# A change to a kernel

A Trainium2 kernel in Tile. Each change is traced through the code before it is run; then its result is given, and at the end why.

## The inputs

From the reference program:

~~~python
D_MODEL = 1024
BATCH = 1
SEQ = 512
DEPTH = 2
DEC_BATCH = 8
DEC_SEQ = 8
PAST_LEN = 4096
PAGE_SIZE = 128
N_EVEN = (DEPTH + 1) // 2
N_ODD = DEPTH // 2
H_A = 4
DK_A = 128
DV_A = 128
W_A = H_A * DV_A
H_B = 4
W_B = D_MODEL // 2
BLK_B = W_B // H_B
LRU_C = 8.0
CONV_W = 4
D_INNER_C = 2 * D_MODEL
P_C = 64
H_C = D_INNER_C // P_C
N_C = 128
G_C = 4
HPG_C = H_C // G_C
CONV_DIM_C = D_INNER_C + 2 * G_C * N_C
IN_C = D_INNER_C + CONV_DIM_C + H_C
IN_EVEN = 2 * H_A * DK_A + 2 * W_A + 2 * W_B
D_FF = -(-8 * D_MODEL // (3 * 256)) * 256
PLE_DIM = 256
CHUNK = 64
EPS = 1e-6
F32 = jnp.float32
kernel_name = 'hgrn2_rglru_mamba2_hybrid_step'
~~~

The reference program's inputs, by name, type and shape:

~~~text
x_prompt: float32 [1, 512, 1024]
x_sample: float32 [8, 8, 1024]
state_hgrn: float32 [1, 8, 4, 128, 128]
state_lru_h: float32 [1, 8, 512]
state_lru_conv: float32 [1, 8, 3, 512]
state_ssm: float32 [1, 8, 32, 64, 128]
state_ssm_conv: float32 [1, 8, 3, 3072]
p_prompt: float32 [2, 1, 512, 256]
p_sample: float32 [2, 8, 8, 256]
g_mix: float32 [2, 1024]
g_ffn: float32 [2, 1024]
g_ple: float32 [2, 1024]
g_final: float32 [1024]
w_even_in: float32 [1, 1024, 3072]
hgrn_lb: float32 [1, 512]
hgrn_gnorm: float32 [1, 512]
lru_conv_w: float32 [1, 4, 512]
lru_conv_b: float32 [1, 512]
lru_wa: float32 [1, 4, 128, 128]
lru_ba: float32 [1, 4, 128]
lru_wx: float32 [1, 4, 128, 128]
lru_bx: float32 [1, 4, 128]
lru_lam: float32 [1, 512]
w_even_out: float32 [1, 1024, 1024]
ssm_in: float32 [1, 1024, 5152]
ssm_conv_w: float32 [1, 4, 3072]
ssm_conv_b: float32 [1, 3072]
ssm_dt_bias: float32 [1, 32]
ssm_a_log: float32 [1, 32]
ssm_d: float32 [1, 32]
ssm_gnorm: float32 [1, 2048]
ssm_out: float32 [1, 2048, 1024]
ffn_w1: float32 [2, 1024, 2816]
ffn_w3: float32 [2, 1024, 2816]
ffn_w2: float32 [2, 2816, 1024]
ple_up: float32 [2, 256, 1024]
ple_gate: float32 [2, 1024, 1024]
~~~

## The kernel

This version passes the check below. Parts that the changes do not touch are left out, as marked.

~~~python
import math
from contextlib import ExitStack
import numpy as np
import concourse.bacc as _bacc
import concourse.bass as bass
import concourse.tile as tile
from concourse import mybir
from concourse._compat import with_exitstack
from concourse.bass_utils import run_bass_kernel_spmd
F = mybir.dt.float32
R = mybir.dt.float32r
I32 = mybir.dt.int32
U8 = mybir.dt.uint8
AF = mybir.ActivationFunctionType
OP = mybir.AluOpType
P = 128
D = 1024
KD = D // P
SEQ = 512
NB = 8
LB = 8
T = SEQ + NB * LB
HF = T // 2
NCH = SEQ // P
EPS = 1e-6
DFF = 2816
NF = DFF // P
CW = 4
LRU_C = 8.0
NH = 4
TP = (CW - 1) + SEQ + NB * (CW - 1 + LB)
TC = TP - (CW - 1)
SB0 = SEQ + CW - 1
SBW = CW - 1 + LB
NG = 4
RAW, WPRE = 2, 3
UPB, UB, YB, EB, ECB, LOOK = 1, 7, 12, 1, 1, 2
OUT_AT = {4: [(0, range(0, 4))], 5: [(0, range(4, 8))], 8: [(1, range(0, 4))], 9: [(1, range(4, 8))],
          12: [(2, range(0, 3))], 13: [(2, range(3, 5))], 14: [(2, range(5, 7))], 15: [(2, range(7, 8)), (3, range(8))]}
GT = [[4 * g, 4 * g + 1, 4 * g + 2, 4 * g + 3, 16 + g, 20 + g] for g in range(NG)]
LEVELS = (64, 32, 16, 8, 4, 2, 1)
def param_table():
    names = [("g_mix", 2 * KD), ("g_ffn", 2 * KD), ("g_ple", 2 * KD), ("g_final", KD), ("lb", 4), ("gnorm", 4),
             ("lcw", 16), ("lcb", 4), ("lba", 4), ("lbx", 4), ("lam", 4), ("scw", 96), ("scb", 24), ("sgn", 16),
             ("sd", 16), ("dtb", 1), ("alog", 1), ("lh0", 4 * NB)]
    off, at = {}, 0
    for n, w in names:
        off[n] = at
        at += w
    return off, at
PAR, NPAR = param_table()
def const_table():
    names = [("ident", P), ("ones", P), ("smask", T), ("tri", P), ("tri8", 64), ("blk", NB), ("vblk", NB), ("sel", 32), ("psel", 64)]
    off, at = {}, 0
    for n, w in names:
        off[n] = at
        at += w
    return off, at
CST, NCST = const_table()
@with_exitstack
def trunk(ctx, tc, a, stop=None):
    nc = tc.nc
    V, S, G, PE = nc.vector, nc.scalar, nc.gpsimd, nc.tensor
    cp = ctx.enter_context(tc.tile_pool(name="const", bufs=1))
    wp = ctx.enter_context(tc.tile_pool(name="weights", bufs=2))
    ac = ctx.enter_context(tc.tile_pool(name="acts", bufs=16))
    tp = ctx.enter_context(tc.tile_pool(name="tmp", bufs=2))
    pm = ctx.enter_context(tc.tile_pool(name="pmm", bufs=2, space=bass.MemoryType.PSUM))
    pq = ctx.enter_context(tc.tile_pool(name="psc", bufs=2, space=bass.MemoryType.PSUM))
    cst = cp.tile([P, NCST], F, name="cst")
    par = cp.tile([P, NPAR], F, name="par")
    x = [cp.tile([P, T], F, name=f"x{k}") for k in range(KD)]
# ... lines 73 to 77 left out
    def c_(name, w, rows=P):
        return cst[:rows, CST[name]:CST[name] + w]
# ... lines 80 to 82 left out
    def pcol(name, i=0, n=1):
        return par[:, PAR[name] + i:PAR[name] + i + n]
    def v2(t):
        return t.rearrange("p (a b) -> p a b", a=2)
    def seqs(t, w):
        return t[:, SEQ:].rearrange("p (b w) -> p b w", w=w)
    def smp_in(up):
        return up[:, SB0:].rearrange("p (b w) -> p b w", w=SBW)
    def smp_out(u):
        return smp_in(u)[:, :, :LB]
    def pad_evac(up, ps, r, buf):
        smp = smp_in(up)
        G.memset(up[:, :3], 0.0)
        G.tensor_copy(smp[:, :, :3], buf.rearrange("p (b w) -> p b w", w=3))
        V.tensor_tensor(up[:, 3:3 + HF], ps[:, 0, :], r[:, :HF], op=OP.mult)
        V.tensor_tensor(up[:, 3 + HF:3 + SEQ], ps[:, 1, :SEQ - HF], r[:, HF:SEQ], op=OP.mult)
        V.tensor_tensor(smp[:, :, 3:], ps[:, 1, SEQ - HF:].rearrange("p (b w) -> p b w", w=LB), seqs(r, LB), op=OP.mult)
    def conv_state(up, out):
        G.tensor_copy(out[:, :3], up[:, SEQ:SEQ + 3])
        G.tensor_copy(out[:, 3:].rearrange("p (b w) -> p b w", w=3), smp_in(up)[:, :, SBW - 3:])
    def tmp(tag, bufs=2, w=T, dt=F):
        return tp.tile([P, w], dt, tag=tag, name=tag, bufs=bufs)
    def bank(name="s", tag="s"):
        return pq.tile([P, 512], F, tag=tag, name=name)
    def split(src, pool, tag, scale=None, n=T, bufs=None):
        hi = pool.tile([P, n], R, tag=tag + "h", name=tag + "h", bufs=bufs)
        lo = pool.tile([P, n], R, tag=tag + "l", name=tag + "l", bufs=bufs)
        if scale is None:
            S.activation(hi, src, AF.Copy)
            V.tensor_tensor(lo, src, hi.bitcast(F), op=OP.subtract)
        else:
            S.activation(hi, src, AF.Copy, scale=scale)
            V.scalar_tensor_tensor(lo, src, scale, hi.bitcast(F), op0=OP.mult, op1=OP.subtract)
        return hi, lo
    def wraw(ap, kt):
        raw = wp.tile([P, 1024], F, tag="raw", name="wraw", bufs=RAW)[:, :kt * P]
        nc.sync.dma_start(raw, ap)
        return raw
    def wsplit(raw, kt, pool, bufs):
        hi = pool.tile([P, 1024], R, tag="whi", name="whi", bufs=bufs)[:, :kt * P]
        lo = pool.tile([P, 1024], R, tag="wlo", name="wlo", bufs=bufs)[:, :kt * P]
        S.activation(hi, raw, AF.Copy)
        V.tensor_tensor(lo, raw, hi.bitcast(F), op=OP.subtract)
        return hi, lo
    def wload(ap, kt):
        return wsplit(wraw(ap, kt), kt, wp, 2)
    def mm_half(ps, wts, acts, s, last_first=False):
        n = len(acts)
        for j, k in enumerate(reversed(range(n)) if last_first else range(n)):
            m = acts[k]
            wh, wl = wts[k // 8]
            cols = slice((k % 8) * P, (k % 8 + 1) * P)
            h, l = (t[s] if isinstance(t, tuple) else t[:, s * HF:(s + 1) * HF] for t in m)
            for i, (w, v) in enumerate(((wh, h), (wh, l), (wl, h))):
                PE.matmul(ps, w[:, cols], v, start=(j == 0 and i == 0), stop=(j == n - 1 and i == 2))
    def wtiles(ap, n):
        return [wload(ap[:, k * P:min(k + 8, n) * P], min(8, n - k)) for k in range(0, n, 8)]
    def gemm(ap, acts, by_half=True, last_first=False):
        ps = pm.tile([P, 2, 512], F, tag="mm", name="mm")
        n = len(acts)
        if not by_half:
            for k0 in range(0, n, 6):
                kt = min(6, n - k0)
                wh, wl = wload(ap[:, k0 * P:(k0 + kt) * P], kt)
                for j in range(kt):
                    k = k0 + j
                    h, l = acts[k]
                    for i, (w, m) in enumerate(((wh, h), (wh, l), (wl, h))):
                        for s in range(2):
                            PE.matmul(ps[:, s, :HF], w[:, j * P:(j + 1) * P], m[:, half(s)],
                                      start=(k == 0 and i == 0), stop=(k == n - 1 and i == 2))
            return ps[:, :, :HF]
        wts = wtiles(ap, n)
        for s in range(2):
            mm_half(ps[:, s, :HF], wts, acts, s, last_first)
        return ps[:, :, :HF]
    def chunk(c):
        return slice(c * P, (c + 1) * P) if c < NCH else slice(SEQ, T)
    def rnorm(accs, n, lo, hi, outs):
        w = hi - lo
        nch = -(-w // P)
        last = w - (nch - 1) * P
        ps = bank("ssq")
# ... lines 166 to 169 left out
        ms = tp.tile([P, nch], F, tag="ms", name="ms")
        y = tp.tile([P, nch], F, tag="ry", name="ry")
        t = tp.tile([P, nch], F, tag="rt", name="rt")
        V.tensor_scalar(ms, ps[:, :nch], 1.0 / n, EPS, op0=OP.mult, op1=OP.add)
        V.tensor_scalar(t.bitcast(I32), ms.bitcast(I32), 1, None, op0=OP.logical_shift_right)
        V.tensor_scalar(y.bitcast(I32), t.bitcast(I32), -1.0, float(0x5F3759DF), op0=OP.mult, op1=OP.add)
        for _ in range(3):
            V.scalar_tensor_tensor(t, y, -0.5, y, op0=OP.mult, op1=OP.mult)
            V.tensor_tensor(t, t, ms, op=OP.mult)
            V.scalar_tensor_tensor(y, t, 1.5, y, op0=OP.add, op1=OP.mult)
        dg = tmp("t1", 2)
        f = nch - 1
        V.tensor_tensor(dg[:, :f * P].rearrange("p (c m) -> p c m", m=P), ident[:, None, :].to_broadcast([P, f, P]),
                        y[:, :f, None].to_broadcast([P, f, P]), op=OP.mult)
        V.tensor_scalar(dg[:, f * P:w], ident[:, P - last:], y[:, f:], None, op0=OP.mult)
        for b0 in range(0, w, 512):
            b1 = min(w, b0 + 512)
            pb = bank("rbc")
            for c0 in range(b0, b1, P):
                c1 = min(w, c0 + P)
                PE.matmul(pb[:, c0 - b0:c1 - b0], ones, dg[:, c0:c1], start=True, stop=True)
            for out, sc in outs:
                S.activation(out[:, lo + b0:lo + b1], pb[:, :b1 - b0], AF.Copy, scale=sc)
    def half(s):
        return slice(s * HF, (s + 1) * HF)
    class XIn:
        def __init__(self, gname=None, gi=0, norm=True):
            self.gname, self.gi, self.norm = gname, gi, norm
            self.parts = [[[None, None], [None, None]] for _ in range(KD)]
            self.r = None
        def cut(self, s, k):
            scale = None if self.gname is None else pcol(self.gname, self.gi + k)
            hi, lo = split(x[k][:, half(s)], ac, "xa", scale=scale, n=HF)
            self.parts[k][0][s], self.parts[k][1][s] = hi, lo
        def half(self, s):
            if self.norm:
                if self.r is None:
                    self.r = tmp("rb", 2)
                acc = tp.tile([P, HF], F, tag="ach", name="ach", bufs=1)
            for k in range(KD):
                self.cut(s, k)
                if self.norm:
                    square_add(acc, x[k][:, half(s)], k == 0)
                if k % 4 == 3:
                    yield
            if self.norm:
                rnorm([acc], D, s * HF, (s + 1) * HF, [(self.r, 1.0)])
        def whole(self):
            self.r = tmp("rb", 2)
            acc = tmp("acc", 1)
            for k in range(KD):
                square_add(acc, x[k], k == 0)
                self.cut(0, k)
            rnorm([acc], D, 0, T, [(self.r, 1.0)])
            for k in range(KD):
                self.cut(1, k)
            return self
        def both(self):
            for s in range(2):
                run(self.half(s))
            return self
        @property
        def acts(self):
            return [(tuple(h), tuple(l)) for h, l in self.parts]
    def run(gen):
        for _ in gen:
            pass
    def square_add(acc, src, first):
        if first:
            S.activation(acc, src, AF.Square)
        else:
            sq = tmp("t2", 2)[:, :src.shape[-1]]
            S.activation(sq, src, AF.Square)
            V.tensor_tensor(acc, acc, sq, op=OP.add)
    def out_proj(w, acts, r=None, by_half=True, last_first=True, ms=range(KD)):
        for m in ms:
            ps = gemm(w[m], acts, by_half, last_first)
            for s in range(2):
                xh, src = x[m][:, half(s)], ps[:, s]
                if r is not None:
                    t = tmp("t1", 2)[:, :HF]
                    V.tensor_tensor(t, src, r[:, half(s)], op=OP.mult)
                    G.tensor_tensor(xh, xh, t, op=OP.add)
                else:
                    V.tensor_tensor(xh, src, xh, op=OP.add)
    def wcols(w, k0, n):
        return [w[m][:, k0 * P:(k0 + n) * P] for m in range(KD)]
    def transpose_chunks(src, dst):
        ps = bank("tr")
        for c in range(NCH):
            PE.transpose(ps[:, chunk(c)], src[:, chunk(c)], ident)
        S.activation(dst[:, :NCH, :], ps.rearrange("p (c m) -> p c m", c=NCH), AF.Copy)
        ps = bank("trs")
        PE.transpose(ps[:64, :P], src[:, SEQ:T], ident)
        S.activation(dst[:64, NCH, :], ps[:64, :P], AF.Copy)
    def even_mixer():
        xin = XIn("g_mix", 0).both()
        acts, r = xin.acts, xin.r
        w_in, w_out = a["w_ein"], a["w_eout"]
        with ExitStack() as es:
            hp = es.enter_context(tc.tile_pool(name="even", bufs=2))
            msk = hp.tile([P, 8, P], U8, tag="msk", name="msk", bufs=1)
            raw = wp.tile([P, 1024], F, tag="raw", name="mraw", bufs=RAW)
            nc.sync.dma_start(raw, a["msk"])
            V.tensor_copy(msk.rearrange("p a b -> p (a b)"), raw)
            lbt = hp.tile([P, 16], F, tag="lbt", name="lbt", bufs=1)
# ... lines 276 to 285 left out
            gn4 = hp.tile([P, NH], F, tag="gn4", name="gn4", bufs=1)
            V.tensor_scalar(gn4, pcol("gnorm", 0, NH), 0.25, None, op0=OP.mult)
            def lru_consts():
                n = 4
                t = hp.tile([P, 40], F, tag="lruc", name="lruc", bufs=1)
# ... lines 291 to 311 left out
            lcv = hp.tile([P, NH, NB * 3], F, tag="lcv", name="lcv", bufs=1)
            nc.sync.dma_start(lcv, a["lc0"])
            lco = hp.tile([P, NH, 27], F, tag="lco", name="lco", bufs=1)
            lho = hp.tile([P, NH, 9], F, tag="lho", name="lho", bufs=1)
            lw = hp.tile([P, 8, P], F, tag="lw", name="lw", bufs=1)
            nc.sync.dma_start(lw, a["w_lru"])
            def lru(i):
                ub = gemm(w_in[20 + i], acts)
                up = hp.tile([P, TP], F, tag="up", name="up", bufs=1)
                pad_evac(up, ub, r, lcv[:, i, :])
                conv_state(up, lco[:, i, :])
                ut = hp.tile([P, TP], F, tag="lu", name="lu", bufs=1)
# ... lines 324 to 328 left out
                def gate(wi, bias):
                    ps = pm.tile([P, 2, 512], F, tag="mm", name="gate")
                    for s in range(2):
                        PE.matmul(ps[:, s, :TC // 2], lw[:, wi, :], u[:, s * (TC // 2):(s + 1) * (TC // 2)],
                                  start=True, stop=True)
                    th = hp.tile([P, TC], F, tag="lt", name="lt", bufs=3)
                    S.activation(v2(th), ps[:, :, :TC // 2], AF.Tanh, bias=bias, scale=0.5)
                    return th
# ... lines 337 to 340 left out
                av = hp.tile([P, TC], F, tag="lt", name="la", bufs=3)
# ... lines 342 to 348 left out
                st = hp.tile([P, 9], F, tag="lst", name="lst", bufs=1)
# ... lines 350 to 360 left out
                yg = hp.tile([P, T], F, tag="yo", name="yo", bufs=8)
# ... lines 362 to 366 left out
            def head(h):
                fz = gemm(w_in[4 + h], acts)
                z = hp.tile([P, T], F, tag="hz", name="hz", bufs=3)
                V.tensor_tensor(v2(z), fz, v2(r), op=OP.mult)
                t1 = hp.tile([P, T], F, tag="ht", name="ht", bufs=2)
                t2 = hp.tile([P, T], F, tag="ht", name="ht2", bufs=2)
# ... lines 373 to 383 left out
                b = hp.tile([P, T], F, tag="hb", name="hb", bufs=3)
# ... lines 385 to 387 left out
                q = hp.tile([P, T], F, tag="hq", name="hq", bufs=3)
# ... lines 389 to 396 left out
                vt = hp.tile([P, 5, P], F, tag="vt", name="vt", bufs=2)
                transpose_chunks(v, vt)
                yield
                am = hp.tile([P, SEQ + 64], F, tag="am", name="am", bufs=2)
                G.memset(am, 0.0)
                def scores(lhs, rhs, li, sample):
                    ps = bank("lev")
                    for c in range(NCH):
                        PE.matmul(ps[:, chunk(c)], lhs[:, chunk(c)], rhs[:, chunk(c)], start=True, stop=True)
                    V.copy_predicated(am[:, :SEQ].rearrange("p (c m) -> p c m", c=NCH),
                                      msk[:, li:li + 1, :].to_broadcast([P, NCH, P]),
                                      ps.rearrange("p (c m) -> p c m", c=NCH))
                    if sample:
                        ps = bank("levs")
                        PE.matmul(ps[:64, :64], lhs[:, SEQ:T], rhs[:, SEQ:T], start=True, stop=True)
                        V.copy_predicated(am[:64, SEQ:], msk[:64, li, :64], ps[:64, :64])
                scores(k, q, 7, True)
                yield
                for li, m in enumerate(LEVELS):
                    w = T if m <= 4 else SEQ
                    nb = w // (2 * m)
                    def lv(t_):
                        return t_[:, :w].rearrange("p (n h m) -> p n h m", h=2, m=m)
                    d = hp.tile([P, T], F, tag="hd", name="hd", bufs=2)
                    mt = hp.tile([P, T], F, tag="hm", name="hm", bufs=2)
# ... lines 422 to 436 left out
                g = hp.tile([P, T], F, tag="yo", name="yo", bufs=8)
# ... lines 438 to 441 left out
                eb = hp.tile([P, T], F, tag="heb", name="heb", bufs=2)
                S.activation(eb, b, AF.Exp)
                G.tensor_tensor(q, q, eb, op=OP.mult)
                d = hp.tile([P, T], F, tag="hd", name="hdk", bufs=2)
# ... lines 446 to 451 left out
                kt = hp.tile([P, 5, P], F, tag="kt", name="kt", bufs=1)
# ... lines 453 to 456 left out
                for c in range(NCH):
# ... lines 458 to 462 left out
                    ns = hp.tile([P, P], F, tag="st", name="st", bufs=2)
# ... lines 464 to 470 left out
                s0 = hp.tile([P, NB, P], F, tag="s0", name="s0", bufs=2)
# ... lines 472 to 477 left out
                vb = hp.tile([64, NB, P], F, tag="vb", name="vb", bufs=1)
# ... lines 479 to 493 left out
                o = hp.tile([P, T], F, tag="ho", name="ho", bufs=1)
# ... lines 495 to 505 left out
            def split_out(os):
                parts = [[split(o[:, half(s)], ac, "xa", n=HF) for s in range(2)] for o in os]
                return [tuple(zip(*p)) for p in parts]
            def proj_b():
                acts_b = split_out(ob)
                for m in range(KD):
                    out_proj(wcols(w_out, 4, 4), acts_b, ms=[m])
                    yield
            for _ in range(3):
                next(heads[0])
            for k in range(NH + 1):
                lev = heads[k] if k < NH else iter(())
                tail = heads[k - 1] if k else iter(())
                fill = [t_ for t_ in (heads[k + 1:k + 2] + lrus[k:k + 1])]
                if k == NH:
                    nc.sync.dma_start(a["lco"], lco)
                    nc.sync.dma_start(a["lho"], lho)
                    fill = [proj_b()]
                todo = [0] * 8 if len(fill) == 1 else [1, 0, 1, 0, 1, 0, 1]
                for i in range(8):
                    if k < NH:
                        next(lev)
                    next(tail, None)
                    if todo:
                        next(fill[todo.pop(0)], None)
            out_proj(wcols(w_out, 0, 4), split_out(oa))
    def odd_mixer(xin):
        acts, r = xin.acts, xin.r
        w_in, w_out = a["w_sin"], a["w_sout"]
        with ExitStack() as es:
            hp = es.enter_context(tc.tile_pool(name="odd", bufs=2))
            kp = hp.tile([P, 137], F, tag="kp", name="kp", bufs=1)
# ... lines 538 to 543 left out
            cpads = [hp.tile([P, 2, 4, 32], F, tag=f"cpad{i}", name="cpad", bufs=1) for i in range(2)]
            for t_ in cpads:
                G.memset(t_, 0.0)
            sel = hp.tile([P, 32], R, tag="sel", name="sel", bufs=1)
            S.activation(sel, c_("sel", 32), AF.Copy)
            pd = gemm(a["w_dt"], acts)
            dt = hp.tile([P, T], F, tag="u", name="dt", bufs=UB)
            V.tensor_tensor(v2(dt), pd, v2(r), op=OP.mult)
            e = tmp("t1", 2)
            u = tmp("t1", 2)
            l = tmp("t2", 2)
            S.activation(e, dt, AF.Abs, bias=pcol("dtb"))
            S.activation(e, e, AF.Exp, scale=-1.0)
            V.tensor_scalar(u, e, 1.0, None, op0=OP.add)
            S.activation(l, u, AF.Ln)
            V.scalar_tensor_tensor(u, u, -1.0, e, op0=OP.add, op1=OP.subtract)
            V.tensor_tensor(l, l, u, op=OP.subtract)
            V.tensor_scalar(dt, dt, pcol("dtb"), 0.0, op0=OP.add, op1=OP.max)
            V.tensor_tensor(dt, dt, l, op=OP.add)
            la = tmp("t2", 2)
            V.tensor_scalar(la, dt, aneg, None, op0=OP.mult)
            cum = hp.tile([P, T], F, tag="u", name="cum", bufs=UB)
            V.tensor_tensor_scan(cum, smask, la, 0.0, op0=OP.mult, op1=OP.add)
            chl = hp.tile([P, T], R, tag="chl", name="chl", bufs=1)
            S.activation(chl, cum, AF.Copy)
            V.tensor_tensor(chl[32:64, :], cum[32:64, :], chl[32:64, :].bitcast(F), op=OP.subtract)
            wd = tmp("t2", 2)
            cp3, wp3 = (t_[:32, :SEQ].rearrange("p (c m) -> p c m", m=P) for t_ in (cum, wd))
            V.tensor_tensor(wp3, cp3[:, :, P - 1:P].to_broadcast([32, NCH, P]), cp3, op=OP.subtract)
            cs3, ws3 = (t_[:32, SEQ:].rearrange("p (c m) -> p c m", m=LB) for t_ in (cum, wd))
            V.tensor_tensor(ws3, cs3[:, :, LB - 1:LB].to_broadcast([32, NB, LB]), cs3, op=OP.subtract)
            S.activation(wd[:32, :], wd[:32, :], AF.Exp)
            tm = hp.tile([P, 3, 5, 32], F, tag="tm", name="tm", bufs=1)
            for i, (src, sc) in enumerate(((dt, 1.0), (cum, 1.0), (wd, 1.0))):
                ps = bank("tmp")
                for c in range(5):
                    cc = chunk(c)
                    n = cc.stop - cc.start
                    PE.transpose(ps[:n, c * 32:(c + 1) * 32], src[:32, cc], ident[:32, :32])
                S.activation(tm[:, i, :NCH, :], ps[:, :P].rearrange("p (c h) -> p c h", h=32), AF.Copy, scale=sc)
                S.activation(tm[:64, i, NCH, :], ps[:64, P:P + 32], AF.Copy, scale=sc)
            dtT, cuT, wT = tm[:, 0], tm[:, 1], tm[:, 2]
            pe_ = hp.tile([P, 2 * P], F, tag="dupb", name="ecp", bufs=1)[:32, :P]
            G.memset(pe_, 0.0)
            G.tensor_copy(pe_.rearrange("p (i w) -> p i w", w=32)[:, :, :16],
                          cum[:32, SEQ:].rearrange("p (i w) -> p i w", w=16))
            S.activation(pe_, pe_, AF.Exp)
            ps = bank("ect")
            PE.transpose(ps[:, :32], pe_, ident[:32, :32])
            ecT = hp.tile([P, 32], F, tag="ecT", name="ecT", bufs=1)
            S.activation(ecT, ps[:, :32], AF.Copy)
            ps = bank("el")
            for c in range(12):
                o = c * P + P - 1 if c < NCH else SEQ + (c - NCH) * LB + LB - 1
                PE.matmul(ps[:, c * 32:(c + 1) * 32], chl[:, o:o + 1].to_broadcast([P, P]), sel, start=True, stop=True)
            el = hp.tile([P, 12, 32], F, tag="el", name="el", bufs=1)
            S.activation(el, ps[:, :384].rearrange("p (c h) -> p c h", h=32), AF.Exp)
            def dup(src, rows=P, f=None, tag="dup"):
                n = 2 if f is None else 1
                tok = src[:rows, SEQ:] if f is None else src[:rows, SEQ + 32 * f:SEQ + 32 * f + 32]
                d = hp.tile([P, n * P], F, tag=tag, name="dup", bufs=1)
                V.tensor_copy(d[:rows].rearrange("p (f d t) -> p f d t", f=n, d=4),
                              tok.rearrange("p (f t) -> p f t", f=n)[:, :, None, :].to_broadcast([rows, n, 4, 32]))
                return d
            dws = hp.tile([P, 2, 32], F, tag="dws", name="dws", bufs=1)
            V.tensor_tensor(wd[:32, SEQ:], dt[:32, SEQ:], wd[:32, SEQ:], op=OP.mult)
            pd = dup(wd, 32, tag="dupb")
            ps = bank("dws")
            for f in range(2):
                PE.transpose(ps[:, f * 32:(f + 1) * 32], pd[:32, f * P:(f + 1) * P], ident[:32, :32])
            S.activation(dws, ps[:, :64].rearrange("p (f h) -> p f h", f=2), AF.Copy)
            def tile_of(tag, bufs, w=T, dt=F):
                return hp.tile([P, w], dt, tag=tag, name=tag, bufs=bufs)
            def unit_tile(dt=F):
                return hp.tile([P, T], dt, tag="u", name="u", bufs=UB)
            def box(tag, bufs, a_, w=P, dt=F):
                return hp.tile([P, a_, w], dt, tag=tag, name=tag, bufs=bufs)
            def conv_tile(i, out, scv, sco):
                ps = gemm(w_in[16 + i], acts)
                up = tile_of("up", UPB, TP)
                pad_evac(up, ps, r, scv)
                conv_state(up, sco)
                u = tile_of("cu", 1, TP)
                uc = u[:, :TC]
                V.tensor_scalar(uc, up[:, :TC], cw[:, i:i + 1], cb_[:, i:i + 1], op0=OP.mult, op1=OP.add)
                for k in range(1, CW):
                    V.scalar_tensor_tensor(uc, up[:, k:k + TC], cw[:, 24 * k + i:24 * k + i + 1], uc, op0=OP.mult, op1=OP.add)
                S.activation(up[:, :TC], uc, AF.Tanh)
                V.scalar_tensor_tensor(out[:, :SEQ], up[:, :SEQ], 1.0, u[:, :SEQ], op0=OP.add, op1=OP.mult)
                V.scalar_tensor_tensor(seqs(out, LB), smp_out(up), 1.0, smp_out(u), op0=OP.add, op1=OP.mult)
            class Group:
                pass
            def bc_conv(g):
                q = Group()
                q.g, q.ya = g, []
                q.scv = hp.tile([P, 6, 24], F, tag="scv", name="scv", bufs=2)
                nc.sync.dma_start(q.scv, a["sc0"][g])
                q.sco = hp.tile([P, 6, 27], F, tag="sco", name="sco", bufs=2)
                q.B = tile_of("bf", 1)
                conv_tile(16 + g, q.B, q.scv[:, 4, :], q.sco[:, 4, :])
                q.C = tile_of("cf", 2)
                conv_tile(20 + g, q.C, q.scv[:, 5, :], q.sco[:, 5, :])
                return q
            def prelude(q):
                g, Bf, Cf = q.g, q.B, q.C
                q.bt = box("bt", 1, NCH)
                ps = bank("tr")
                for c in range(NCH):
                    PE.transpose(ps[:, chunk(c)], Bf[:, chunk(c)], ident)
                S.activation(q.bt, ps.rearrange("p (c m) -> p c m", c=NCH), AF.Copy)
                q.gm = tile_of("gm", 1)
                ps = bank("g")
                for c in range(NCH):
                    PE.matmul(ps[:, chunk(c)], Bf[:, chunk(c)], Cf[:, chunk(c)], start=True, stop=True)
                V.tensor_tensor(q.gm[:, :SEQ].rearrange("p (c m) -> p c m", m=P), ps.rearrange("p (c m) -> p c m", m=P),
                                c_("tri", P)[:, None, :].to_broadcast([P, NCH, P]), op=OP.mult)
                ps = bank("gs")
                PE.matmul(ps[:64, :64], Bf[:, SEQ:], Cf[:, SEQ:], start=True, stop=True)
                V.tensor_tensor(q.gm[:64, SEQ:], ps[:64, :64], c_("tri8", 64, 64), op=OP.mult)
                q.cpad = cpads[g % 2]
                for j in range(2):
                    src = Cf[:, SEQ:].rearrange("p (i j l) -> p j i l", j=2, l=LB)[:, j]
                    G.tensor_copy(q.cpad[:, j, :, j * LB:(j + 1) * LB], src)
                bq = dup(Bf, tag="dupb")
                q.bm = hp.tile([P, 2, 4, P], R, tag="bm", name="bm", bufs=1)
                ps = bank("bts")
                for f in range(2):
                    PE.transpose(ps[:, f * P:(f + 1) * P], bq[:, f * P:(f + 1) * P], ident)
                br = tile_of("br", 1, 2 * P, R)
                S.activation(br, ps[:, :2 * P], AF.Copy)
                V.tensor_tensor(br[64:96], ps[64:96, :2 * P], br[64:96].bitcast(F), op=OP.subtract)
                for f in range(2):
                    G.tensor_tensor(q.bm[:, f], br.bitcast(F)[:, None, f * P:(f + 1) * P].to_broadcast([P, 4, P]),
                                    c_("blk", 4)[:, :, None].to_broadcast([P, 4, P]), op=OP.mult)
            def x_conv(q, m):
                xs = unit_tile()
                conv_tile(4 * q.g + m, xs, q.scv[:, m, :], q.sco[:, m, :])
                if m == 3:
                    nc.sync.dma_start(a["sco"][q.g], q.sco)
                return xs
            def z_gate(q, m):
                pz = gemm(w_in[4 * q.g + m], acts)
                zt = unit_tile()
                V.tensor_tensor(v2(zt), pz, v2(r), op=OP.mult)
                th = tmp("t1", 2)
                S.activation(th, zt, AF.Tanh, scale=0.5)
                V.scalar_tensor_tensor(zt, th, 1.0, zt, op0=OP.add, op1=OP.mult)
                return zt
            def scan(q, m, xs, sz):
                h0 = q.g * 8 + 2 * m
                hs = slice(h0, h0 + 2)
                u = 4 * q.g + m
                def chd(t_):
                    return t_.rearrange("p c (h q) -> p c h q", q=64)
                def hb(t3, c, rows=P):
                    n = c.stop - c.start
                    return t3[:rows, c, hs][:, :, :, None].to_broadcast([rows, n, 2, 64])
                s0 = box("s0", 2, NB)
                nc.sync.dma_start(s0, a["ss0"][u])
                pt = bank("xt").rearrange("p (c m) -> p c m", m=P)
                for c in range(NCH):
                    PE.transpose(pt[:, c, :], xs[:, chunk(c)], ident)
                xd = box("xd", 2, 5)
                V.tensor_tensor(chd(xd[:, :NCH]), chd(pt), hb(dtT, slice(0, NCH)), op=OP.mult)
                xh = box("xh", 1, NCH)
                G.tensor_tensor(chd(xh), chd(xd[:, :NCH]), hb(wT, slice(0, NCH)), op=OP.mult)
                pt = bank("xts").rearrange("p (c m) -> p c m", m=P)
                PE.transpose(pt[:64, 0, :], xs[:, SEQ:], ident)
                dx = dup(xs)
                for f in range(2):
                    PE.transpose(pt[:, 1 + f, :], dx[:, f * P:(f + 1) * P], ident)
                V.tensor_tensor(chd(xd[:64, NCH:]), chd(pt[:64, :1]), hb(dtT, slice(NCH, NCH + 1), 64), op=OP.mult)
                xf = box("xf", 1, 2)
                V.tensor_tensor(chd(xf), chd(pt[:, 1:3]), hb(dws, slice(0, 2)), op=OP.mult)
                xr = box("xr", 2, 2, P, R)
                S.activation(xr, xf, AF.Copy)
                V.tensor_tensor(xr[32:64], xf[32:64], xr[32:64].bitcast(F), op=OP.subtract)
                pd = bank("ds").rearrange("p (c m) -> p c m", m=P)
                for c in range(NCH):
# ... lines 723 to 725 left out
                for c in range(1, NCH):
                    for j in range(2):
                        o = slice(64 * j, 64 * j + 64)
                        V.scalar_tensor_tensor(st[:, c, o], st[:, c - 1, o], el[:, c, h0 + j:h0 + j + 1], pd[:, c, o],
                                               op0=OP.mult, op1=OP.add)
                nc.sync.dma_start(a["ssp"][:, h0 * 64:(h0 + 2) * 64], st[:, NCH - 1, :])
                yield
                yi = bank("yi")
                for b in range(NB):
# ... lines 735 to 737 left out
                V.tensor_tensor(chd(ys), chd(yi[:, None, :P]), ecT[:, None, hs][:, :, :, None].to_broadcast([P, 1, 2, 64]),
                                op=OP.mult)
                G.tensor_tensor(chd(s0), chd(s0), hb(el, slice(NCH, NCH + NB)), op=OP.mult)
                for f in range(2):
                    ps = bank("us").rearrange("p (j m) -> p j m", m=P)
                    for j in range(4):
                        PE.matmul(ps[:, j, :], q.bm[:, f, j, :], xr[:, f, :], start=True, stop=True)
                    V.tensor_tensor(s0[:, 4 * f:4 * f + 4], s0[:, 4 * f:4 * f + 4], ps, op=OP.add)
                nc.sync.dma_start(a["sss"][u], s0)
                es = hp.tile([64, 2, 64], F, tag="es", name="es", bufs=2)
                ps = bank("cbs")
                for j in range(2):
                    PE.matmul(ps[:64, j * 64:(j + 1) * 64], sel[:, h0 + j:h0 + j + 1].to_broadcast([P, 64]), chl[:, SEQ:],
                              start=True, stop=True)
                for j in range(2):
                    S.activation(es[:, j, :], ps[:64, j * 64:(j + 1) * 64], AF.Relu, bias=cuT[:64, NCH, h0 + j:h0 + j + 1],
# ... lines 754 to 756 left out
                E = box("E", EB, 2, SEQ)
                Ec = box("Ec", ECB, 2, SEQ - P)
                for j in range(2):
                    h = h0 + j
                    cb = bank("cb")
                    PE.matmul(cb, sel[:, h:h + 1].to_broadcast([P, P]), chl[:, :SEQ], start=True, stop=True)
                    for c in range(NCH):
                        S.activation(E[:, j, chunk(c)], cb[:, chunk(c)], AF.Relu, bias=cuT[:, c, h:h + 1], scale=-1.0)
                    S.activation(Ec[:, j, :], cb[:, P:], AF.Exp)
                S.activation(E, E, AF.Exp, scale=-1.0)
                V.tensor_tensor(E, E, q.gm[:, None, :SEQ].to_broadcast([P, 2, SEQ]), op=OP.mult)
                G.tensor_tensor(Ec, Ec, q.C[:, None, P:SEQ].to_broadcast([P, 2, SEQ - P]), op=OP.mult)
                rows = [slice(64 * j, 64 * j + 64) for j in range(2)]
                yq = bank("yq", "o")
                PE.matmul(yq[:, :64], ys[:, 0, :], c_("psel", 64), start=True, stop=False)
                for j in range(2):
                    PE.matmul(yq[rows[j], :64], xd[:64, NCH, rows[j]], es[:, j, :], start=False, stop=True)
                yp = bank("yp", "o")
                for c in range(NCH):
                    for j in range(2):
                        PE.matmul(yp[rows[j], chunk(c)], xd[:, c, rows[j]], E[:, j, chunk(c)], start=True, stop=(c == 0))
                    for j in range(2 if c else 0):
                        PE.matmul(yp[rows[j], chunk(c)], st[:, c - 1, rows[j]], Ec[:, j, chunk(c - 1)], start=False, stop=True)
                sd = pcol("sd", u)
                y = xs
                V.scalar_tensor_tensor(y[:, :SEQ], y[:, :SEQ], sd, yp, op0=OP.mult, op1=OP.add)
                V.scalar_tensor_tensor(y[:, SEQ:], y[:, SEQ:], sd, yq[:, :64], op0=OP.mult, op1=OP.add)
                G.tensor_tensor(y, y, sz, op=OP.mult)
                scale = sgh[:, u:u + 1]
                last = q.g == NG - 1
                if last:
                    q.ya.append(tuple(zip(*[split(y[:, half(s)], ac, "xa", scale=scale, n=HF) for s in range(2)])))
                else:
                    hi, lo = (hp.tile([P, T], R, tag="ya", name="ya", bufs=YB) for _ in range(2))
                    S.activation(hi, y, AF.Copy, scale=scale)
                    q.ya.append((hi, lo))
                if m == 0:
                    q.acc = tmp("acc", 1)
                    S.activation(q.acc, y, AF.Square)
                else:
                    sq = tmp("t2", 2)
                    S.activation(sq, y, AF.Square)
                    V.tensor_tensor(q.acc, q.acc, sq, op=OP.add)
                if not last:
                    V.scalar_tensor_tensor(lo, y, scale, hi.bitcast(F), op0=OP.mult, op1=OP.subtract)
            def group_norm(q):
                q.rg = tmp("rb", 2)
                rnorm([q.acc], 4 * 512, 0, T, [(q.rg, 1.0)])
            def group_out(q, ms):
                out_proj(wcols(w_out, 4 * q.g, 4), q.ya, q.rg, ms=ms)
            groups, xs, zs = {}, {}, {}
            units = 4 * NG
            def feed(u):
                if u < units and u not in xs:
                    if u % 4 == 0:
                        groups[u // 4] = bc_conv(u // 4)
                    xs[u] = x_conv(groups[u // 4], u % 4)
            def gate(u):
                if u < units:
                    zs[u] = z_gate(groups[u // 4], u % 4)
            for u in range(LOOK):
                feed(u)
            prelude(groups[0])
            gate(0)
            for u in range(units):
                q = groups[u // 4]
                if u % 4 == 0 and u:
                    prelude(q)
                sc = scan(q, u % 4, xs[u], zs[u])
                next(sc)
                if u % 4 == 0 and u:
                    group_norm(groups[u // 4 - 1])
                for _ in sc:
                    pass
                if u == units - 1:
                    group_norm(q)
                feed(u + LOOK)
                gate(u + 1)
                for g_, ms in OUT_AT.get(u, []):
                    group_out(groups[g_], ms)
    def ffn(i):
        xin = XIn("g_ffn", i * KD).whole()
        acts, r = xin.acts, xin.r
        w1, w3, w2 = a["w1"][i], a["w3"][i], a["w2"][i]
        with tc.tile_pool(name=f"ffn{i}", bufs=11) as hp:
            for part in range(2):
                hs = []
                for f in range(part * 11, part * 11 + 11):
                    p1 = gemm(w1[f], acts)
                    u = tmp("t1", 2)
                    V.tensor_tensor(v2(u), p1, v2(r), op=OP.mult)
                    s = tmp("t2", 2)
                    S.activation(s, u, AF.Silu)
                    p3 = gemm(w3[f], acts)
                    V.tensor_tensor(s, s, r, op=OP.mult)
                    V.tensor_tensor(v2(s), p3, v2(s), op=OP.mult)
                    hs.append(split(s, hp, "h"))
                out_proj(wcols(w2, part * 11, 11), hs, by_half=False)
    def ple_up(i, hp):
        pa = []
        for k in range(2):
            pt = tmp("t1", 2)
            nc.sync.dma_start(pt, a["pT"][i][:, k, :])
            pa.append(split(pt, hp, "pa", bufs=2))
        ev = [[hp.tile([P, 2, HF], F, tag="ev", name="ev", bufs=8) for _ in range(KD // 2)] for _ in range(2)]
        for m in range(KD):
            pe = gemm(a["wup"][i][m], pa)
            for s in range(2):
                S.activation(ev[s][m // 2][:, m % 2, :], pe[:, s], AF.Copy, scale=0.5)
        return ev
    def ple(i, ha, ev, after):
        with tc.tile_pool(name=f"pleb{i}", bufs=KD - WPRE) as hb:
            acts = XIn(norm=False).both().acts
            wts = []
            for m in range(KD):
                raw = wraw(a["wg"][i][m], KD)
                wts.append([wsplit(raw, KD, *((ha, WPRE) if m < WPRE else (hb, KD - WPRE)))])
            def chain(s, acc):
                r = tmp("rb", 2)
                rnorm([acc[:, :HF], acc[:, HF:]], D, s * HF, (s + 1) * HF, [(r, 1.0)])
                yield
                for m in range(KD):
                    v = ev[s][m // 2][:, m % 2, :]
                    eng = G if m % 2 else V
                    eng.tensor_tensor(v, v, r[:, half(s)], op=OP.mult)
                    xs_ = x[m][:, half(s)]
                    V.scalar_tensor_tensor(xs_, v, pcol("g_ple", i * KD + m), xs_, op0=OP.mult, op1=OP.add)
                yield from after(s)
            prev = iter(())
            for s in range(2):
                acc = tmp("acc", 1)
                for j in range(KD // 2):
                    pg = pm.tile([P, 2, 512], F, tag="mm", name="mmg")
                    for q in range(2):
                        mm_half(pg[:, q, :HF], wts[2 * j + q], acts, s)
                    th = tmp("t2", 2)
                    v = ev[s][j]
                    S.activation(v2(th), pg[:, :, :HF], AF.Tanh, scale=0.5)
                    V.scalar_tensor_tensor(v, v2(th), 1.0, v, op0=OP.add, op1=OP.mult)
                    square_add(acc, v.rearrange("p a b -> p (a b)"), j == 0)
                    next(prev, None)
                run(prev)
                prev = chain(s, acc)
            run(prev)
    def final(s):
        acc = tp.tile([P, HF], F, tag="ach", name="ach", bufs=1)
        for k in range(KD):
            square_add(acc, x[k][:, half(s)], k == 0)
        yield
        r = tmp("rb", 2)
        rnorm([acc], D, s * HF, (s + 1) * HF, [(r, 1.0)])
        yield
        for k in range(KD):
            xs_ = x[k][:, half(s)]
            V.scalar_tensor_tensor(xs_, xs_, pcol("g_final", k), r[:, half(s)], op0=OP.mult, op1=OP.mult)
            nc.sync.dma_start(a["yT"][:, k, half(s)], xs_)
    def dump():
        for k in range(KD):
            nc.sync.dma_start(a["yT"][:, k, :], x[k])
    mid = XIn("g_mix", KD)
    for i, mixer, after in ((0, even_mixer, mid.half), (1, lambda: odd_mixer(mid), final)):
# ... lines 918 to 920 left out
        with tc.tile_pool(name=f"plea{i}", bufs=WPRE) as ha:
# ... lines 922 to 928 left out
def tilew(w):
    k, m = w.shape
    return np.ascontiguousarray(w.reshape(k // P, P, m // P, P).transpose(2, 1, 0, 3)).reshape(m // P, P, k)
def fm(v):
    return np.ascontiguousarray(v.T.reshape(-1, P, v.shape[0]).transpose(1, 0, 2))
def cols(v):
    return np.asarray(v).reshape(-1, P).T
def consts():
# ... lines 937 to 951 left out
        same = i[:, None] // (2 * w) == i[None, :] // (2 * w)
        m[:, li, :] = same & (i[:, None] // w % 2 == 0) & (i[None, :] // w % 2 == 1)
    m[:, 7, :] = np.eye(P)
    return c, m.reshape(P, -1)
def pack(i):
    i = {k: np.asarray(v) for k, v in i.items()}
    cst, msk = consts()
    par = np.zeros((P, NPAR), np.float32)
    def put(name, v):
        par[:, PAR[name]:PAR[name] + v.shape[1]] = v
# ... lines 962 to 974 left out
    put("dtb", cols(np.tile(i["ssm_dt_bias"][0], 4)))
    put("alog", cols(np.tile(i["ssm_a_log"][0], 4)))
    put("lh0", i["state_lru_h"][0].reshape(NB, NH, P).transpose(2, 1, 0).reshape(P, -1))
    m = {"cst": cst, "msk": msk, "par": par}
    m["xT"] = fm(np.concatenate([i["x_prompt"][0], i["x_sample"].reshape(-1, D)]))
    m["pT"] = np.stack([fm(np.concatenate([i["p_prompt"][l, 0], i["p_sample"][l].reshape(-1, 256)])) for l in range(2)])
    m["w_ein"] = tilew(i["w_even_in"][0])
    m["w_eout"] = tilew(i["w_even_out"][0])
    m["w_lru"] = np.ascontiguousarray(np.concatenate([i["lru_wa"][0], i["lru_wx"][0]]).transpose(1, 0, 2))
    for n, s in (("w1", "ffn_w1"), ("w3", "ffn_w3"), ("w2", "ffn_w2"), ("wup", "ple_up"), ("wg", "ple_gate")):
        m[n] = np.stack([tilew(i[s][l]) for l in range(2)])
    m["hg0"] = np.ascontiguousarray(i["state_hgrn"][0].transpose(1, 2, 0, 3))
    m["lc0"] = np.ascontiguousarray(i["state_lru_conv"][0].reshape(NB, 3, NH, P).transpose(3, 2, 0, 1)).reshape(P, NH, 24)
    m["w_sin"] = tilew(i["ssm_in"][0][:, :5120])
    m["w_dt"] = tilew(np.tile(i["ssm_in"][0][:, 5120:], (1, 4)))[0]
    m["w_sout"] = tilew(i["ssm_out"][0])
    m["ss0"] = np.ascontiguousarray(i["state_ssm"][0].reshape(NB, 4 * NG, P, P).transpose(1, 3, 0, 2))
    m["sc0"] = np.ascontiguousarray(i["state_ssm_conv"][0].reshape(NB, 3, 24, P).transpose(3, 2, 0, 1)).reshape(P, 24, 24)
    m["sc0"] = np.stack([m["sc0"][:, GT[g]] for g in range(NG)])
    return m
OUTS = {"yT": (P, KD, T), "hgp": (NH, P, P), "hgs": (NH, P, NB, P), "lco": (P, NH, 27), "lho": (P, NH, 9),
        "ssp": (P, 2048), "sss": (4 * NG, P, NB, P), "sco": (NG, P, 6, 27)}
def kernel(**inputs):
    m = pack(inputs)
    nc = _bacc.Bacc("TRN2", target_bir_lowering=False, num_devices=1)
    aps = {n: nc.dram_tensor(n, v.shape, mybir.dt.from_np(v.dtype), kind="ExternalInput").ap() for n, v in m.items()}
    for n, s in OUTS.items():
        aps[n] = nc.dram_tensor(n, s, F, kind="ExternalOutput").ap()
    with tile.TileContext(nc, schedule_with_timeline_sim=True) as tc:
        trunk(tc, aps)
    o = run_bass_kernel_spmd(nc, [m], core_ids=[0]).results[0]
    y = np.ascontiguousarray(o["yT"].transpose(2, 1, 0)).reshape(T, D)
    c = np.ascontiguousarray
    hgs = c(o["hgs"].transpose(2, 0, 1, 3))[None]
    lh = c(o["lho"].transpose(2, 1, 0)).reshape(1 + NB, 512)
    lc = c(o["lco"].reshape(P, NH, 1 + NB, 3).transpose(2, 3, 1, 0)).reshape(1 + NB, 3, 512)
    ssp = c(o["ssp"].reshape(P, 32, 64).transpose(1, 2, 0))[None, None]
    sss = c(o["sss"].reshape(4 * NG, P, NB, 2, 64).transpose(2, 0, 3, 4, 1)).reshape(1, NB, 32, 64, P)
    sc = np.empty((P, 24, 27), np.float32)
    for g in range(NG):
        sc[:, GT[g]] = o["sco"][g]
    sc = c(sc.reshape(P, 24, 1 + NB, 3).transpose(2, 3, 1, 0)).reshape(1 + NB, 3, 3072)
    return (y[None, :SEQ], y[SEQ:].reshape(NB, LB, D), o["hgp"][None, None], hgs, lh[None, :1], lh[None, 1:],
            lc[None, :1], lc[None, 1:], ssp, sss, sc[None, :1], sc[None, 1:])
~~~

## The check

Each version is built for the chip and then run in the instruction-level simulator with its race detector on. The run must end, and the outputs must be finite and agree with the reference within bounds. A version can fail by a data race, a semaphore race, a deadlock, NaN or inf, wrong values, a read of memory that it has not written, or a refusal by the build. The simulator fills memory that was never written with NaN and refuses most reads of bytes that still belong to an earlier tile. Tile gives a tile its slot at its first write; tiles of one tag take their slots in the order in which the code first writes them, while other ready work may be reordered; a deadlock over slots is found when the kernel is built.

## Change 1, to the kernel above

~~~diff
--- before.py
+++ after.py
@@ -34,8 +34,9 @@
 SBW = CW - 1 + LB
 NG = 4
 RAW, WPRE = 2, 3
-UPB, UB, YB, EB, ECB, LOOK = 1, 7, 12, 1, 1, 2
-OUT_AT = {4: [(0, range(0, 4))], 5: [(0, range(4, 8))], 8: [(1, range(0, 4))], 9: [(1, range(4, 8))],
+UPB, XSB, SZB, YB, EB, ECB, LOOK, GLOOK = 1, 4, 4, 10, 1, 1, 2, 1
+PIPE = [(1, 1), (0, 2), (1, 1)]
+OUT_AT = {4: [(0, range(8))], 8: [(1, range(8))],
           12: [(2, range(0, 3))], 13: [(2, range(3, 5))], 14: [(2, range(5, 7))], 15: [(2, range(7, 8)), (3, range(8))]}
 GT = [[4 * g, 4 * g + 1, 4 * g + 2, 4 * g + 3, 16 + g, 20 + g] for g in range(NG)]
 LEVELS = (64, 32, 16, 8, 4, 2, 1)
@@ -547,7 +548,7 @@
             sel = hp.tile([P, 32], R, tag="sel", name="sel", bufs=1)
             S.activation(sel, c_("sel", 32), AF.Copy)
             pd = gemm(a["w_dt"], acts)
-            dt = hp.tile([P, T], F, tag="u", name="dt", bufs=UB)
+            dt = hp.tile([P, T], F, tag="sz", name="dt", bufs=SZB)
             V.tensor_tensor(v2(dt), pd, v2(r), op=OP.mult)
             e = tmp("t1", 2)
             u = tmp("t1", 2)
@@ -562,7 +563,7 @@
             V.tensor_tensor(dt, dt, l, op=OP.add)
             la = tmp("t2", 2)
             V.tensor_scalar(la, dt, aneg, None, op0=OP.mult)
-            cum = hp.tile([P, T], F, tag="u", name="cum", bufs=UB)
+            cum = hp.tile([P, T], F, tag="sz", name="cum", bufs=SZB)
             V.tensor_tensor_scan(cum, smask, la, 0.0, op0=OP.mult, op1=OP.add)
             chl = hp.tile([P, T], R, tag="chl", name="chl", bufs=1)
             S.activation(chl, cum, AF.Copy)
@@ -614,8 +615,6 @@
             S.activation(dws, ps[:, :64].rearrange("p (f h) -> p f h", f=2), AF.Copy)
             def tile_of(tag, bufs, w=T, dt=F):
                 return hp.tile([P, w], dt, tag=tag, name=tag, bufs=bufs)
-            def unit_tile(dt=F):
-                return hp.tile([P, T], dt, tag="u", name="u", bufs=UB)
             def box(tag, bufs, a_, w=P, dt=F):
                 return hp.tile([P, a_, w], dt, tag=tag, name=tag, bufs=bufs)
             def conv_tile(i, out, scv, sco):
@@ -676,14 +675,14 @@
                     G.tensor_tensor(q.bm[:, f], br.bitcast(F)[:, None, f * P:(f + 1) * P].to_broadcast([P, 4, P]),
                                     c_("blk", 4)[:, :, None].to_broadcast([P, 4, P]), op=OP.mult)
             def x_conv(q, m):
-                xs = unit_tile()
+                xs = tile_of("xs", XSB)
                 conv_tile(4 * q.g + m, xs, q.scv[:, m, :], q.sco[:, m, :])
                 if m == 3:
                     nc.sync.dma_start(a["sco"][q.g], q.sco)
                 return xs
             def z_gate(q, m):
                 pz = gemm(w_in[4 * q.g + m], acts)
-                zt = unit_tile()
+                zt = tile_of("sz", SZB)
                 V.tensor_tensor(v2(zt), pz, v2(r), op=OP.mult)
                 th = tmp("t1", 2)
                 S.activation(th, zt, AF.Tanh, scale=0.5)
@@ -744,6 +743,7 @@
                         PE.matmul(ps[:, j, :], q.bm[:, f, j, :], xr[:, f, :], start=True, stop=True)
                     V.tensor_tensor(s0[:, 4 * f:4 * f + 4], s0[:, 4 * f:4 * f + 4], ps, op=OP.add)
                 nc.sync.dma_start(a["sss"][u], s0)
+                yield
                 es = hp.tile([64, 2, 64], F, tag="es", name="es", bufs=2)
                 ps = bank("cbs")
                 for j in range(2):
@@ -766,6 +766,7 @@
                 S.activation(E, E, AF.Exp, scale=-1.0)
                 V.tensor_tensor(E, E, q.gm[:, None, :SEQ].to_broadcast([P, 2, SEQ]), op=OP.mult)
                 G.tensor_tensor(Ec, Ec, q.C[:, None, P:SEQ].to_broadcast([P, 2, SEQ - P]), op=OP.mult)
+                yield
                 rows = [slice(64 * j, 64 * j + 64) for j in range(2)]
                 yq = bank("yq", "o")
                 PE.matmul(yq[:, :64], ys[:, 0, :], c_("psel", 64), start=True, stop=False)
@@ -817,21 +818,26 @@
             for u in range(LOOK):
                 feed(u)
             prelude(groups[0])
-            gate(0)
+            for u in range(1 + GLOOK):
+                gate(u)
+            scans = {}
+            def step(u, n):
+                if u >= units:
+                    return
+                if u not in scans:
+                    if u % 4 == 0 and u:
+                        prelude(groups[u // 4])
+                    scans[u] = scan(groups[u // 4], u % 4, xs[u], zs[u])
+                for _ in range(n):
+                    next(scans[u], None)
+            step(0, 2)
             for u in range(units):
-                q = groups[u // 4]
-                if u % 4 == 0 and u:
-                    prelude(q)
-                sc = scan(q, u % 4, xs[u], zs[u])
-                next(sc)
-                if u % 4 == 0 and u:
-                    group_norm(groups[u // 4 - 1])
-                for _ in sc:
-                    pass
-                if u == units - 1:
-                    group_norm(q)
+                for du, n in PIPE:
+                    step(u + du, n)
+                if u % 4 == 3:
+                    group_norm(groups[u // 4])
                 feed(u + LOOK)
-                gate(u + 1)
+                gate(u + 1 + GLOOK)
                 for g_, ms in OUT_AT.get(u, []):
                     group_out(groups[g_], ms)
     def ffn(i):
~~~

### Trace

1. Inventory, in diff order.
 - Constants: tag `u` (7 slots) gives way to `xs` (4) and `sz` (4); `YB` goes 12 to 10; `GLOOK=1` and `PIPE` are new; `OUT_AT` outputs groups 0 and 1 whole at u=4 and u=8.
 - `dt` and `cum` move to tag `sz`.
 - `unit_tile` is removed; `x_conv` uses `xs` and `z_gate` uses `sz`.
 - `scan` gains two yields: after the `sss` store, and after the `Ec` multiply. It now has four segments: seg1 to `ssp`, seg2 `yi` to `sss`, seg3 `es`/`E`/`Ec`, seg4 `yq`/`yp`/`y`.
 - The driver gains `scans`, `step`, a prologue `step(0, 2)`, `group_norm` at u%4==3, and `gate(u + 2)`.

2. Space. `xs` plus `sz` is 8 tiles against 7, so +576*4 = 2304 bytes. `YB` loses two, -4608 bytes. The net is -2304 bytes per partition, so nothing grows.

3. Names. `tile_of` is defined before `x_conv` and `z_gate`. Does each step find its inputs? `step(1,1)` at u=0 needs xs[1] (from `feed(1)`, LOOK=2) and zs[1] (prologue gates 0 and 1). `step(4,1)` at u=3 needs groups[1] and xs[4] from `feed(4)` at u=2, and zs[4] from `gate(4)` at u=2, after that feed. At u=15, `step(16,..)` returns at once. All names exist before use.

4. Slots of `xs` and `sz`. At u the feed writes xs[u+2] while xs[u+1] lives, and xs[u] has been used by seg4: three of four. In `sz`, `dt` and `cum` are last read by the setup before the scans, then z0, z1, and one per trip. At the end of trip u only z[u+1] and z[u+2] live. Both counts fit in steady state.

5. Tail of `xa`. For u=12 `split(y..., ac, "xa")` takes slots still held by `acts` (8 x 2 halves = 16). Those are released by `feed(14)`, `feed(15)` and gates 14, 15, later in the code. Can those run first? They use tag `mm`, not the `s` banks. While the split of 12 waits, xs12 to xs15 occupy exactly four slots. z12 is released by `G.tensor_tensor(y, y, sz...)` ahead of the split, leaving z13, z14, z15 in four. The gemms can proceed, so this place has room.

6. `ya`. Group 0 fills 8 of 10 by u=3; u=4 adds two, then `group_out(groups[0])` covers all eight m and frees eight. u=5 asks for the eleventh and twelfth after those reads are written. Group 1 repeats this at u=8. Group 2 uses eight during 8..11, and group 3 uses `xa`. The ten slots suffice. `acc` has one slot: acc(0) is last read by `group_norm` at u=3, acc(1) is written in seg4 of u=4. `rb` has two: the input `r`, and rg(0) read by the outputs at u=4, before rg(1) at u=7. At u=15 rg(3) comes before the last read of rg(2), but `r` had its last reader at u=13.

7. Scan tiles across the new overlap. In trip u, seg1 of u+1 precedes seg3 and seg4 of u. `xd` (2): xd(u) is still needed by `yq` and `yp`, and xd(u+1) takes the other slot. `xh` and `xf` (1) are consumed within seg1. `xr` (2) and `s0` (2) fit. `E` and `Ec` (1): seg4(u) comes before seg3(u+1). `es` has two. The allocations of `st` and `ys` are in left-out lines; they are not judged.

8. Group tiles, at the group boundary. Trip u=3 runs:
 - `step(4, 1)`: 4 is not in `scans`, 4 % 4 == 0, so `prelude(groups[1])`, then seg1 of scan 4.
 - `step(3, 2)`: seg3 and seg4 of scan 3, with q = groups[0].
 - `step(4, 1)`: seg2 of scan 4.
 Which group-0 tiles does scan 3 still read after that prelude? `bm` is read in seg2, traced at u=2: closed. `bt` has no printed reader other than possibly the left-out lines in seg1, also traced at u=2. `C` has two slots and C(2) is first written at u=6: closed. `cpads` alternate by g % 2. That leaves `gm`.

9. `q.gm = tile_of("gm", 1)`: one slot. Seg3 of scan 3 has `V.tensor_tensor(E, E, q.gm[:, None, :SEQ]...)`, a read of gm(0) written in the code after prelude(1) first writes gm(1). The slot of gm(0) is released only after all its accessors, that read included. So the first write of gm(1) waits for the E multiply of unit 3. Could the scheduler simply run that multiply earlier, since ready work may be reordered?

10. What the multiply needs: E(3), filled by `S.activation(E[:, j, chunk(c)], cb[...], AF.Relu...)`, which reads `cb = bank("cb")`. `bank` defaults to tag `s`, in pool `pq` with `bufs=2`. Tiles of one tag are first written in code order, so `cb` of unit 3 follows every `s` bank of prelude(1) and of scan 4's seg1.

11. The two slots in prelude(1). `bank("tr")` is evacuated to `bt` and freed. `bank("g")` takes a slot, written by four matmuls of B and C; its only reader is `V.tensor_tensor(q.gm[:, :SEQ]...)`, the blocked first write of gm(1). `bank("gs")` takes the other slot; its only reader writes `q.gm[:64, SEQ:]`, the same gm(1) tile, so it is blocked too. Next in order is `bank("bts")`, which finds both slots held. Seg3's `cbs` and `cb` stand further behind.

12. The cycle: gm(1) waits for release of gm(0); that waits for E(3) times gm(0); that waits for the `cb` banks; those wait behind `bts` for a slot of `s`; the slots are held by `g` and `gs` until gm(1) is written. No alternate order breaks it: tag `o` is separate and in the odd mixer serves only `yq` and `yp`. Before the change, `prelude(q)` ran at u=4 after scan 3 was exhausted, so the read preceded the write.

13. Weighing. Space, names, `xs`/`sz`, `ya`, `rb`, `acc` and the `xa` tail hold on the printed lines. The `gm` cycle at u=3 arises on every schedule and is met while the kernel is built, before any value could be compared. No stale read is expected, because the slot is not handed over while a reader remains. The forecast is a slot deadlock.

Verdict before the run: it deadlocks (chance of passing: 4 in 100).

### Result

The version deadlocked.

~~~text
DeadlockException: Deadlock detected!
Tile s0_10899 (needed by I-10900, InstDMACopy from kernel.py::701) is waiting for a slot of tag 's0' (without tag= or offset=, a tile's tag is its name) of pool 'odd' (bufs=2); all of that tag's slots are held by s0_10070, s0_10354.
Tile bts_10062 (needed by I-10063, InstMatmult from kernel.py::670) is waiting for a slot of tag 's' of pool 'psc' (bufs=2); all of that tag's slots are held by g_10048, gs_10054.
Tile gm_10047 (needed by I-10053, InstTensorTensor from kernel.py::657) is waiting for a slot of tag 'gm' (without tag= or offset=, a tile's tag is its name) of pool 'odd' (bufs=1); all of that tag's slots are held by gm_8938.
Tile dup_10367 (needed by I-10368, InstTensorCopy from kernel.py::606) is waiting for a slot of tag 'dup' (without tag= or offset=, a tile's tag is its name) of pool 'odd' (bufs=1); all of that tag's slots are held by dup_10083.
Tile whi_10680 (needed by I-10682, InstActivation from kernel.py::125) is waiting for a slot of tag 'whi' (without tag= or offset=, a tile's tag is its name) of pool 'weights' (bufs=2); all of that tag's slots are held by whi_10606, whi_10643.
Tile up_11327 (needed by I-11328, InstMemset from kernel.py::96) is waiting for a slot of tag 'up' (without tag= or offset=, a tile's tag is its name) of pool 'odd' (bufs=1); all of that tag's slots are held by up_11073.
Tile wraw_10752 (needed by I-10753, InstDMACopy from kernel.py::120) is waiting for a slot of tag 'raw' of pool 'weights' (bufs=2); all of that tag's slots are held by wraw_10678, wraw_10715.
If the tiles on a line above must be live at the same time, raise bufs= for their tag or give some of them another tag.
  line 1009, in kernel: with tile.TileContext(nc, schedule_with_timeline_sim=True) as tc:
~~~

## Trying a fix

Steps 8 to 12 found it. gm_10047 waits for the single slot of `gm`, held by gm_8938, which scan 3 still needs; bts_10062 waits behind g_10048 and gs_10054. The repair must let both groups' `gm` live at once.

~~~diff
--- before.py
+++ after.py
@@ -651,5 +651,5 @@
                     PE.transpose(ps[:, chunk(c)], Bf[:, chunk(c)], ident)
                 S.activation(q.bt, ps.rearrange("p (c m) -> p c m", c=NCH), AF.Copy)
-                q.gm = tile_of("gm", 1)
+                q.gm = tile_of("gm", 2)
                 ps = bank("g")
                 for c in range(NCH):
~~~

With two slots, gm(1) is written while gm(0) waits for scan 3, so `g` and `gs` drain; gm(2) comes at u=7, after gm(0) was last read at u=3. The added tile costs 2304 bytes per partition, exactly what the change had saved, so the total equals the passing kernel's. Two risks remain: the left-out `st` allocation, where one slot would likely still leave an `s` bank for `cb`, and the `xa` tail, which depends on reordering. Chance of passing: 88 in 100.

The patched version passed the check.

The run confirms that a second `gm` slot clears the deadlock and that the rest, the `xa` tail included, passes the check; it was not run on a chip. The patch cures the fault, adds no order and keeps the whole overlap, giving up the 2304 bytes per partition saved. The forecast's remark on `st` guesses at left-out lines and remains untested. The try's sentence that the repair must let both groups' `gm` live at once is too strong. Running `prelude(groups[1])` and the first segment of scan 4 after scan 3's third segment would also put the old read first, at the price of that overlap at each group boundary.

## Why change 1 failed

The rule that decides the case is Tile's slot rule: a tag's tiles get slots in code order, and a slot is freed only after all accessors of its tile. `PIPE = [(1, 1), (0, 2), (1, 1)]` put the next group's prelude ahead of a read that the one-slot `gm` still owed. In the original kernel scan 3 was exhausted before `prelude(q)` at u=4, which protected that slot.

On a chip. The build stops while the instructions are being ordered, so no program exists and nothing reaches a chip.

The trace in hindsight. The forecast of a slot deadlock was right. Steps 9 to 12 decided it and hold on recount. Step 7 set `st` and `ys` aside as left out, and step 8 did so for the readers of `bt`; the patched version passed with those allocations unchanged. It also bore out the room that steps 4 to 6 found for `xs`, `sz`, `xa`, `ya`, `acc` and `rb` at later trips, which the first run never reached.

To carry over. When a change starts later work early, list each tag whose slots are all still held by tiles with reads to come. A first write that waits there is harmless if those reads can finish without it. It deadlocks when they need a slot, such as a PSUM bank, that comes later in code order and stays held or queued behind the waiting write. Then move the reads or the write, or add a slot.
